# A change to a kernel

A Trainium2 kernel in raw Bass for eight cores. Each change is traced through the code before it is run; then its result is given, and at the end why.

## The inputs

From the reference program:

~~~python
D_MODEL = 1024
BATCH = 8
SEQ = 2048
DEPTH = 1
GRID_W = 64
MEM_LEN = 256
NA_HEADS = 8
NA_HEAD_DIM = 64
NA_WIDTH = NA_HEADS * NA_HEAD_DIM
NA_KH_MAX = 8
NA_KW = 16
NA_QB = 16
NA_KB = 32
HG_HEADS = 4
HG_KDIM = 128
HG_VDIM = 128
HG_QK = HG_HEADS * HG_KDIM
HG_V = HG_HEADS * HG_VDIM
HG_CHUNK = 64
MEM_HEADS = 4
MEM_HEAD_DIM = 128
MEM_WIDTH = MEM_HEADS * MEM_HEAD_DIM
N_BRANCH = 3
D_FF = 4 * D_MODEL
ALPHA = (2.0 * DEPTH) ** 0.25
BETA = (8.0 * DEPTH) ** -0.25
LN_EPS = 1e-5
RMS_EPS = 1e-6
_IN_SIZES = (NA_WIDTH, NA_WIDTH, NA_WIDTH, HG_QK, HG_V, HG_V, HG_QK, HG_QK, MEM_WIDTH, N_BRANCH * D_MODEL)
_IN_COL_SCALE = (1.0, 1.0, BETA, 1.0, BETA, 1.0, 1.0, 1.0, 1.0, 1.0)
IN_COLS = sum(_IN_SIZES)
def setup_inputs(seed: int = 0) -> dict:
    key = jax.random.key(seed)
    ks = jax.random.split(key, 20)
    f32 = jnp.float32
    nrm = lambda k, shape, s: jax.random.normal(k, shape, f32) * s
    col_scale = jnp.asarray(np.concatenate([np.full(n, s, np.float32) for n, s in zip(_IN_SIZES, _IN_COL_SCALE)]))
    mem_kv_scale = jnp.concatenate([jnp.ones((MEM_WIDTH,), f32), jnp.full((MEM_WIDTH,), BETA, f32)])
    return {
        "x": nrm(ks[0], (BATCH, SEQ, D_MODEL), 1.0),
        "mem": nrm(ks[1], (BATCH, MEM_LEN, D_MODEL), 1.0),
        "ln_emb_g": 1.0 + nrm(ks[2], (D_MODEL,), 0.02),
        "ln_emb_b": nrm(ks[3], (D_MODEL,), 0.02),
        "w_in": nrm(ks[4], (DEPTH, D_MODEL, IN_COLS), D_MODEL ** -0.5) * col_scale,
        "na_rpb": nrm(ks[5], (DEPTH, NA_HEADS, 2 * NA_KH_MAX - 1, 2 * NA_KW - 1), 0.02),
        "hg_lb_logits": nrm(ks[6], (2, DEPTH + 1, HG_QK), 0.5),
        "hg_norm_g": 1.0 + nrm(ks[7], (DEPTH, HG_V), 0.02),
        "w_mem_kv": nrm(ks[8], (DEPTH, D_MODEL, 2 * MEM_WIDTH), D_MODEL ** -0.5) * mem_kv_scale,
        "w_branch_na": nrm(ks[9], (DEPTH, NA_WIDTH, D_MODEL), BETA * NA_WIDTH ** -0.5),
        "w_branch_hg": nrm(ks[10], (DEPTH, HG_V, D_MODEL), BETA * HG_V ** -0.5),
        "w_branch_mem": nrm(ks[11], (DEPTH, MEM_WIDTH, D_MODEL), BETA * MEM_WIDTH ** -0.5),
        "w_out": nrm(ks[12], (DEPTH, D_MODEL, D_MODEL), BETA * D_MODEL ** -0.5),
        "ln1_g": 1.0 + nrm(ks[13], (DEPTH, D_MODEL), 0.02),
        "ln1_b": nrm(ks[14], (DEPTH, D_MODEL), 0.02),
        "w_ff1": nrm(ks[15], (DEPTH, D_MODEL, D_FF), BETA * D_MODEL ** -0.5),
        "w_ff2": nrm(ks[16], (DEPTH, D_FF, D_MODEL), BETA * D_FF ** -0.5),
        "ln2_g": 1.0 + nrm(ks[17], (DEPTH, D_MODEL), 0.02),
        "ln2_b": nrm(ks[18], (DEPTH, D_MODEL), 0.02),
    }
~~~

## The kernel

This version passes the check below. Parts that the changes do not touch are left out, as marked.

~~~python
import numpy as np
from contextlib import ExitStack
import concourse.bass as bass
import concourse.mybir as mybir
from concourse.bass_utils import run_bass_kernel_spmd
F32 = mybir.dt.float32
BF16 = mybir.dt.bfloat16
AF = mybir.ActivationFunctionType
ALU = mybir.AluOpType
T = 2048
D = 1024
NT = 16
ALPHA = 2.0 ** 0.25
LN_EPS = 1e-5
RMS_EPS = 1e-6
NEG = -30000.0
class Arena:
    def __init__(self, big, cap_bytes):
        self.big = big
        self.cap = cap_bytes
    def at(self, off, shape, dt):
        n = 1
        for s in shape[1:]:
            n *= s
        esz = 4 if dt == F32 else 2
        assert off % 4 == 0
        assert off + n * esz <= self.cap, (off, shape, self.cap)
        ap = self.big[:, off // 2: off // 2 + n * esz // 2]
        if dt == F32:
            ap = ap.bitcast(F32)
        if len(shape) == 3:
            ap = ap.rearrange("p (a b) -> p a b", a=shape[1])
        elif len(shape) == 4:
            ap = ap.rearrange("p (a b c) -> p a b c", a=shape[1], b=shape[2])
        if shape[0] != 128:
            ap = ap[0:shape[0]]
        return ap
class Bump:
    def __init__(self, arena, lo, hi):
        self.a = arena
        self.lo = lo
        self.hi = hi
        self.top = lo
    def alloc(self, shape, dt):
        n = 1
        for s in shape[1:]:
            n *= s
        nbytes = n * (4 if dt == F32 else 2)
        nbytes = (nbytes + 63) // 64 * 64
        off = self.top
        assert off + nbytes <= self.hi, ("arena overflow", off, nbytes, self.hi)
        self.top += nbytes
        return self.a.at(off, shape, dt)
def _na_plan():
    rs = lambda r: int(np.clip(r - 4, 0, 24))
    plan = {}
    for j in range(16):
        lo = rs(2 * j) // 2
        hi = (rs(2 * j + 1) + 7) // 2
        plan[j] = list(range(lo, hi + 1))
    return plan
# ... lines 62 to 66 left out
    c0 = np.clip(qc - 8, 0, 48)
# ... lines 68 to 76 left out
def _na_tables(rpb):
# ... lines 78 to 97 left out
    return bias, mask
def _na_offsets(j):
    plan = _na_plan()
    chunks = plan[j]
    delta0 = chunks[0] - j
    boff = (delta0 + 3) * 128
    if 2 <= j <= 13:
        assert len(chunks) == 5 and delta0 == -2
        moff = 0
    else:
        moff = 640 + {0: 0, 1: 512, 14: 1024, 15: 1536}[j]
    return chunks, boff, moff
def _hg_masks():
    s = np.arange(128)[:, None]
    t = np.arange(128)[None, :]
    same = (s // 64) == (t // 64)
    mf = (same & (s <= t)).astype(np.float32)
    mb = (same & (s >= t)).astype(np.float32)
    return mf, mb
CAP = 211968
KB = 1024
class Eng:
    def __init__(self, e):
        self.e = e
        self.held = None
        self.passed = {}
    def wait_ge(self, sem, value):
        if value <= 0 or self.passed.get(sem.name, 0) >= value:
            return
        if self.held is not None:
            self.e.wait_ge(self.held[0], self.held[1])
        self.held = (sem, value)
        self.passed[sem.name] = value
    def go(self, ins, sem=None):
        if self.held is not None:
            ins._wait_ge(self.held[0], self.held[1])
            self.held = None
        if sem is not None:
            ins.then_inc(sem, 1)
    def dma(self, out, in_, sem):
        if self.held is not None:
            self.e.wait_ge(self.held[0], self.held[1])
            self.held = None
        self.e.dma_start(out=out, in_=in_).then_inc(sem, 16)
def build_program():
    nc = bass.Bass("TRN2", target_bir_lowering=False)
    def din(name, shape):
        return nc.dram_tensor(name, list(shape), F32, kind="ExternalInput").ap()
# ... lines 146 to 165 left out
    y_d = nc.dram_tensor("y", [T, D], F32, kind="ExternalOutput").ap()
    with ExitStack() as stack:
        big = stack.enter_context(nc.sbuf_tensor("big", [128, CAP // 2], BF16))
        pp = [stack.enter_context(nc.psum_tensor(f"pp{i}", [128, 1024], F32)) for i in range(4)]
        A = Arena(big, CAP)
        pe, act, dve, pool, sp = Eng(nc.tensor), Eng(nc.scalar), Eng(nc.vector), Eng(nc.gpsimd), Eng(nc.sync)
        def bank(k):
            return pp[k // 2][:, (k % 2) * 512:(k % 2) * 512 + 512]
        def sem(name):
            return stack.enter_context(nc.semaphore(name))
        def wsrc(ap):
            return ap.rearrange("(c p) n -> p c n", p=128)
        cb = Bump(A, 0, 12 * KB)
        ident = cb.alloc([128, 128], F32)
        hgm = cb.alloc([128, 2, 128], F32)
        lbl = cb.alloc([128, 16], F32)
# ... lines 182 to 184 left out
        hgn = cb.alloc([128, 4], F32)
        identb = cb.alloc([128, 128], BF16)
        epsln = cb.alloc([128, 1], F32)
        epsrms = cb.alloc([128, 1], F32)
        lnsm = [cb.alloc([128, 32], F32) for _ in range(6)]
        rec_s = [cb.alloc([128, 8], F32) for _ in range(4)]
        scanm = cb.alloc([128, 1024], BF16)
# ... lines 192 to 195 left out
        RA, RB, RC, RD, TOP = 20 * KB, 52 * KB, 100 * KB, 132 * KB, CAP
        x0T = A.at(RA, [128, 8, T], BF16)
        NX = 8
        xs = [A.at(RB + 4 * KB * i, [128, D], F32) for i in range(NX)]
        xb = [A.at(RB + 37 * KB + 2 * KB * i, [128, D], BF16) for i in range(4)]
        y_naT = A.at(RB, [128, 4, T], BF16)
        y_hgT = A.at(RB + 16 * KB, [128, 4, T], BF16)
        y_memT = A.at(RB + 32 * KB, [128, 4, T], BF16)
        ph = Bump(A, RC, TOP)
        wbuf = [ph.alloc([128, 8, 640], BF16) for _ in range(2)]
        ph_mark = ph.top
        qT = ph.alloc([128, 4, T], BF16)
        kT = ph.alloc([128, 4, T], BF16)
        vaug = ph.alloc([128, 16, 8, 66], BF16)
        namask = ph.alloc([128, 2688], F32)
        nabias = [ph.alloc([128, 896], F32) for _ in range(2)]
        sc = [ph.alloc([128, 640], F32) for _ in range(3)]
        pT = [ph.alloc([128, 640], BF16) for _ in range(3)]
        yst = ph.alloc([128, 16, 128], F32)
        wna = [A.at(RC, [128, 8, 512], BF16), A.at(RC + 8 * KB, [128, 8, 512], BF16),
               yst.rearrange("p a b -> p (a b)").bitcast(BF16).rearrange("p (a b) -> p a b", a=8)]
        nx = Bump(A, RB + 16 * KB, RB + 48 * KB)
        Bh = [nx.alloc([128, 2688], BF16) for _ in range(4)]
        ystraw = nx.alloc([128, 16, 2, 66], F32)
        recn = lnsm[5][:, 0:32].rearrange("p (j h o) -> p j h o", j=16, h=2)
        HGQ, HGF, HGB, HGO = 0, 1, 2, 3
        hp = Bump(A, RC, TOP)
        whs = [hp.alloc([128, 8, 128], BF16) for _ in range(4)]
        whv = A.at(hp.top, [128, 8, 512], BF16)
        sogT = hp.alloc([128, T], F32)
        vh = hp.alloc([128, 16, 512], BF16)
        vblk = hp.alloc([128, 16, 256], BF16)
        q32 = hp.alloc([128, T], F32)
        sK = hp.alloc([128, T], F32)
        GI = hp.alloc([128, T], F32)
# ... lines 231 to 244 left out
        junk = hz.alloc([128, 4, 128], BF16)
        ph.top = ph_mark
        memst = [ph.alloc([128, D], F32) for _ in range(2)]
        memT = ph.alloc([128, 8, 256], BF16)
        kmT = ph.alloc([128, 4, 256], BF16)
        vma = ph.alloc([128, 2, 4, 130], BF16)
        qmT = ph.alloc([128, 4, T], BF16)
        pm = [ph.alloc([128, 8, 512], BF16) for _ in range(2)]
        ystm = [ph.alloc([128, 512], F32) for _ in range(2)]
        mergedT = A.at(RC, [128, 8, T], BF16)
        wout = A.at(RD, [128, 8, D], BF16)
# ... lines 256 to 273 left out
        NXB = 2
        x1b = [hr.alloc([128, D], BF16), A.at(148 * KB, [128, D], BF16)]
        NG, NL = 8, 3
        d_const, d_gb = sem("d_const"), sem("d_gb")
        g_eps, v_lb, a_lb, v_om = sem("g_eps"), sem("v_lb"), sem("a_lb"), sem("v_om")
        d_x0 = [sem(f"d_x0_{i}") for i in range(NX)]
        d_id, v_g0, v_x0 = sem("d_id"), sem("v_g0"), sem("v_x0")
        v_st0, v_ag0, a_sq0, v_rc0, v_nm0 = (sem(n) for n in ("v_st0", "v_ag0", "a_sq0", "v_rc0", "v_nm0"))
        a_ln0, p_tr0, a_x0T = sem("a_ln0"), sem("p_tr0"), sem("a_x0T")
        d_wna = [sem(f"d_wna{i}") for i in range(3)]
        d_mask, d_nab = sem("d_mask"), [sem("d_nab0"), sem("d_nab1")]
        g_ones, p_naw, a_nae, g_bias = sem("g_ones"), sem("p_naw"), sem("a_nae"), sem("g_bias")
        p_sc, v_sc, a_pT, p_av, a_av = (sem(n) for n in ("p_sc", "v_sc", "a_pT", "p_av", "a_av"))
        v_rcn, v_yst, p_yna, a_yna = (sem(n) for n in ("v_rcn", "v_yst", "p_yna", "a_yna"))
        d_whs, d_whv = [sem(f"d_whs{i}") for i in range(4)], sem("d_whv")
        g_scm, p_hgw, a_hge, g_idb = sem("g_scm"), sem("p_hgw"), sem("a_hge"), sem("g_idb")
        a_G, g_K, v_I, a_X, v_kt, a_E, v_qt, g_eT = (sem(n) for n in (
            "a_G", "g_K", "v_I", "a_X", "v_kt", "a_E", "v_qt", "g_eT"))
        g_vz, d_vb, p_T, a_T, p_kv, v_R, g_S = (sem(n) for n in ("g_vz", "d_vb", "p_T", "a_T", "p_kv", "v_R", "g_S"))
        p_A, v_At, p_o, a_sq, a_rl1, a_rsd, a_on, p_yT, v_y3 = (sem(n) for n in (
            "p_A", "v_At", "p_o", "a_sq", "a_rl1", "a_rsd", "a_on", "p_yT", "v_y3"))
        d_wkv, d_wmq, d_mem = [sem("d_wk"), sem("d_wv")], sem("d_wmq"), [sem("d_mem0"), sem("d_mem1")]
# ... lines 296 to 314 left out
                start_order.append(("t", 4 + r // 2))
        for tb in range(1, 4):
            for r in range(12):
                start_order.append(("p", tb, r))
                if r % 3 == 2 and tb < 3:
                    start_order.append(("t", 4 * tb + 4 + r // 3))
        na_order = [x[1:] for x in start_order if x[0] == "p"]
        def na_group(tb, r):
            return na_order.index((tb, r))
        na_heads = [(hb, h, j) for hb in range(4) for h in (2 * hb, 2 * hb + 1) for j in range(NT)]
        HV0, HV1 = 10, 6
        def hg_index(kind, h, n):
            if kind == "v":
                return 8 + n if n < HV0 else 12 + n
            if kind == HGO:
                return 28 + 16 * h + n + (4 if h < 3 else 0)
            if h == 0:
                return {HGQ: 0, HGF: 4, HGB: 8 + HV0}[kind] + n
            return 28 + 16 * (h - 1) + {HGF: 0, HGQ: 8, HGB: 12}[kind] + n
# ... lines 334 to 336 left out
        def hg_slot(i):
            b = (7 - i) // 2 if i < 8 else (i - 8) // 2
            return b, (i - (6 - 2 * b) if i < 8 else 2 + i - (8 + 2 * b))
        def hg_cols(ap, b):
            return ap.rearrange("p (s n) -> p s n", s=8)[:, 3 - b:5 + b:2 * b + 1, :]
        def half_of(d, j):
            return j if d == 0 else 1 - j
        def H2(ap, hv):
            return ap[:, hv * 1024:(hv + 1) * 1024]
        def Q(ap, qr):
            return ap[:, qr * 512:(qr + 1) * 512]
        def resid_at(n):
            if n in (30, 31):
                return n - 23
            return n // 4 if n % 4 == 2 and n < 28 else None
        tail_order = []
        for i in range(NT + 2):
# ... lines 354 to 381 left out
        def lncol(slot, c, n=1):
            return lnsm[slot][:, c:c + n]
        def sp_program():
# ... lines 385 to 396 left out
            for h in range(8):
                sp.wait_ge(g_bias, 5 * (h - 1))
                sp.dma(nabias[h % 2], nab_d[h], d_nab[h % 2])
            for h in range(4):
# ... lines 401 to 414 left out
            for i in range(NT):
# ... lines 416 to 420 left out
                if i == 9:
                    sp.dma(g1, lnp_d[2:3, :].to_broadcast([128, D]), d_g1)
                    sp.dma(b1, lnp_d[3:4, :].to_broadcast([128, D]), d_g1)
                sp.dma(x1[i], x_d[i * 128:(i + 1) * 128, :], d_x1[i])
            sp.wait_ge(v_r3, 16)
            sp.dma(g2, lnp_d[4:5, :].to_broadcast([128, D]), d_g2)
            sp.dma(b2, lnp_d[5:6, :].to_broadcast([128, D]), d_g2)
            for i in range(NT):
                sp.wait_ge(v_out, i + 1)
                sp.dma(y_d[i * 128:(i + 1) * 128, :], x1[i], d_y)
            sp.e.wait_ge(d_y, 16 * NT)
        def pool_program():
# ... lines 433 to 435 left out
            for blk in (2, 0, 1):
                if blk == 0:
                    pool.wait_ge(d_id, 16)
                    pool.go(e.tensor_copy(out=identb, in_=ident), g_idb)
                pool.dma(wna[blk].rearrange("p c n -> p (c n)"), w_na_d[blk], d_wna[blk])
            pool.go(e.memset(vaug[:, :, :, 64:66], 1.0), g_ones)
            pool.wait_ge(v_x0, 16)
            pool.wait_ge(p_tr0, 16)
            pool.wait_ge(d_mask, 16)
            for h in range(8):
                pool.wait_ge(d_nab[h % 2], 16 * (h // 2 + 1))
                pool.wait_ge(v_sc, 16 * (h - 3))
                if h >= 2:
                    pool.wait_ge(p_sc, 16 * (h - 2) + 2)
                for (m0, m1, b0) in ((0, 640, 128), (640, 1152, 384), (1152, 1664, 256), (1664, 2176, 128),
                                     (2176, 2688, 0)):
                    pool.go(e.tensor_tensor(out=Bh[h % 4][:, m0:m1], in0=namask[:, m0:m1],
                                            in1=nabias[h % 2][:, b0:b0 + (m1 - m0)], op=ALU.add), g_bias)
            pool.wait_ge(p_naw, 48)
            for kind in (HGQ, HGF):
                pool.dma(whs[kind].rearrange("p c n -> p (c n)"), w_hgs_d[0, kind], d_whs[kind])
            pool.dma(whv.rearrange("p c n -> p (c n)"), w_hgv_d, d_whv)
            for kind in (HGB, HGO):
                pool.dma(whs[kind].rearrange("p c n -> p (c n)"), w_hgs_d[0, kind], d_whs[kind])
            def load_w(kind, h):
                pool.wait_ge(p_hgw, hg_index(kind, h - 1, 3) + 1)
                pool.dma(whs[kind].rearrange("p c n -> p (c n)"), w_hgs_d[h, kind], d_whs[kind])
            def hg_K(h, d, qr):
                pool.wait_ge(a_G, 4 * (2 * h + d) + qr + 1)
                pool.wait_ge(v_om, 2)
                pool.go(e.tensor_scalar(out=Q(sK, qr), in0=Q(sK, qr), scalar1=nomv[:, d * 4 + h:d * 4 + h + 1],
                                        scalar2=omv[:, d * 4 + h:d * 4 + h + 1], op0=ALU.mult, op1=ALU.add), g_K)
            def hg_eT(h, d):
                pool.wait_ge(a_E, 2 * (2 * h + d) + 2)
                pool.wait_ge(g_S, 16 * (h - 1))
                ends = GI.rearrange("p (c s) -> p c s", c=32)
                src = ends[:, :, 63:64] if d == 0 else ends[:, ::-1, 0:1]
                pool.go(e.tensor_copy(out=eT[h % 2][d].rearrange("p (c o) -> p c o", o=1), in_=src), g_eT)
            pool.wait_ge(p_yna, 16)
            pool.wait_ge(a_yna, 16)
            pool.wait_ge(v_yst, 4)
            pool.go(e.memset(scanm, 1.0), g_scm)
            pool.wait_ge(g_scm, 1)
            pool.go(e.memset(scanm.rearrange("p (c s) -> p c s", c=16)[:, :, 0:1], 0.0), g_scm)
            pool.go(e.memset(vblk, 0.0), g_vz)
            for qr in range(4):
                hg_K(0, 0, qr)
            hg_eT(0, 0)
            for qr in range(4):
                hg_K(0, 1, qr)
            hg_eT(0, 1)
            for h in range(4):
                if h >= 1 and h < 3:
                    load_w(HGB, h + 1)
                    load_w(HGQ, h + 1)
# ... lines 491 to 494 left out
                for k in range(8):
                    n = 4 if k < 7 else 3
                    for d in range(2):
# ... lines 498 to 500 left out
                        pool.go(e.tensor_tensor(out=Sbf[d][:, 4 * k + 1:4 * k + 1 + n, :], in0=Rr[d][:, r0:r0 + n, :],
                                                in1=eT[h % 2][d][:, 4 * k:4 * k + n].unsqueeze(2).to_broadcast([128, n, 128]),
                                                op=ALU.mult), g_S)
                    if h + 1 < 4 and k in (4, 5):
                        hg_K(h + 1, 0, 2 * (k - 4))
                        hg_K(h + 1, 0, 2 * (k - 4) + 1)
# ... lines 507 to 543 left out
            def load_w1(g):
                pool.dma(w1[g % 2], wsrc(w_ff1_d[:, g * 512:(g + 1) * 512]), d_w1[g % 2])
            def load_w2(g):
                pool.dma(w2[g % 3], wsrc(w_ff2_d[g * 512:(g + 1) * 512, :]), d_w2[g % 3])
# ... lines 548 to 562 left out
        def pe_program():
            e = nc.tensor
            def x0_T(i):
                bk = bank(6 + i % 2).bitcast(BF16)
                pe.wait_ge(g_idb, 1)
                pe.wait_ge(v_x0, i + 1)
                pe.wait_ge(a_x0T, i - 1)
                for kc in range(8):
                    pe.go(e.transpose(out=bk[:, kc * 128:(kc + 1) * 128], in_=xb[i % 4][:, kc * 128:(kc + 1) * 128],
                                      identity=identb), p_tr0 if kc == 7 else None)
            def na_proj(tb, r):
                g = na_group(tb, r)
# ... lines 575 to 588 left out
                if x[0] == "t":
                    x0_T(x[1])
                else:
                    na_proj(x[1], x[2])
            pe.wait_ge(a_nae, 48)
            pe.wait_ge(g_ones, 1)
            def scores(u):
                hb, h, j = na_heads[u]
                po = (h % 2) * 64
                chunks = _na_offsets(j)[0]
                pe.wait_ge(v_sc, u - 2)
                for ci, c in enumerate(chunks):
                    pe.go(e.matmul(out=pp[u % 3][:, ci * 128:(ci + 1) * 128],
                                   lhsT=kT[po:po + 64, hb, c * 128:(c + 1) * 128],
                                   rhs=qT[po:po + 64, hb, j * 128:(j + 1) * 128], start=True, stop=True),
                          p_sc if ci == len(chunks) - 1 else None)
            def weighted(u):
                hb, h, j = na_heads[u]
                chunks = _na_offsets(j)[0]
                pe.wait_ge(a_pT, u + 1)
                pe.wait_ge(a_av, u - 1)
                pe.wait_ge(a_yna, 4 * hb)
                for ci, c in enumerate(chunks):
                    pe.go(e.matmul(out=bank(6 + u % 2)[:, 0:66], lhsT=pT[u % 3][:, ci * 128:(ci + 1) * 128],
                                   rhs=vaug[:, c, h, :], start=(ci == 0), stop=(ci == len(chunks) - 1)),
                          p_av if ci == len(chunks) - 1 else None)
            for hb in range(4):
                u0 = 32 * hb
                for u in range(u0, u0 + 34):
                    if u < u0 + 32:
                        scores(u)
                    if u >= u0 + 2:
                        weighted(u - 2)
                for j4 in range(4):
                    n = 4 * hb + j4
                    bk = bank(6 + n % 2)
                    pe.wait_ge(v_yst, hb + 1)
                    pe.wait_ge(a_yna, n - 1)
                    for q in range(4):
                        pe.go(e.transpose(out=bk[:, q * 128:(q + 1) * 128], in_=yst[:, j4 * 4 + q, :], identity=ident),
                              p_yna if q == 3 else None)
            pe.wait_ge(a_yna, 16)
            def hg_proj(kind, h, n):
                G = hg_index(kind, h, n)
                bk = bank(G % 3)
                pe.wait_ge(a_hge, G - 2)
                if kind == "v":
                    pe.wait_ge(d_whv, 16)
                else:
                    pe.wait_ge(d_whs[kind], 16 * (h + 1))
                for kc in range(8):
                    if kind == "v":
                        m = e.matmul(out=bk, lhsT=x0T[:, kc, n * 128:(n + 1) * 128], rhs=whv[:, kc, :],
                                     start=(kc == 0), stop=(kc == 7))
                    else:
                        m = e.matmul(out=bk, lhsT=whs[kind][:, kc, :], rhs=x0T[:, kc, n * 512:(n + 1) * 512],
                                     start=(kc == 0), stop=(kc == 7))
                    pe.go(m, p_hgw if kc == 7 else None)
            def hg_T(h, b):
                if b == 1 and h >= 1:
                    pe.wait_ge(v_y3, 4 * h)
                elif b >= 1:
# ... lines 651 to 657 left out
                for s in range(4):
                    for d in range(2):
                        i = 4 * b + s if d == 0 else 15 - 4 * b - s
                        pe.go(e.transpose(out=bk[:, (2 * s + d) * 128:(2 * s + d + 1) * 128],
                                          in_=kt[h % 2][d][:, i * 128:(i + 1) * 128], identity=identb),
                              p_T if s == 3 and d == 1 else None)
            def hg_KV(h, n):
                pe.wait_ge(a_T, 4 * h + n // 4 + 1)
                pe.wait_ge(d_vb, 32 * (h + 1))
                if n < 2:
                    pe.wait_ge(v_At, 8 * h)
                else:
                    pe.wait_ge(v_R, 62 * h + 4 * (n - 1))
                for d in range(2):
                    i = n if d == 0 else 15 - n
                    pe.go(e.matmul(out=bank(3 + n % 2)[:, d * 256:(d + 1) * 256],
                                   lhsT=ktok[(n // 4) % 2][:, 2 * (n % 4) + d, :], rhs=vblk[:, i, :], start=True, stop=True),
                          p_kv if d == 1 else None)
# ... lines 676 to 708 left out
            def hg_yT(h, b):
                pe.wait_ge(a_on, 4 * h + b + 1)
                if b == 0:
                    pe.wait_ge(a_T, 4 * h + 4)
                elif b == 3 and h + 1 < 4:
                    pe.wait_ge(a_T, 4 * (h + 1) + 1)
                else:
                    pe.wait_ge(v_y3, 4 * h + b)
                for q in range(4):
                    pe.go(e.transpose(out=bank(5)[:, q * 128:(q + 1) * 128], in_=on[:, q, :], identity=ident),
                          p_yT if q == 3 else None)
# ... lines 720 to 877 left out
        def act_program():
            e = nc.scalar
            def copy(out, in_, s, func=AF.Copy, scale=1.0):
                act.go(e.activation(out=out, in_=in_, func=func, scale=scale), s)
            act.wait_ge(g_eps, 2)
            def ln0_sqrt(i):
                act.wait_ge(v_ag0, i + 1)
                act.go(e.activation(out=lnst[:, i, 2:3], in_=lnst[:, i, 1:2], func=AF.Sqrt, bias=epsln[:, 0:1],
                                    scale=1.0), a_sq0)
            def x0_evict(i):
                act.wait_ge(p_tr0, i + 1)
                copy(x0T[:, :, i * 128:(i + 1) * 128], bank(6 + i % 2).bitcast(BF16).rearrange("p (a b) -> p a b", a=8),
                     a_x0T)
            def na_evict(tb, r):
                g = na_group(tb, r)
                act.wait_ge(p_naw, g + 1)
                bk = bank(g % 6)
                if r < 8:
                    copy((qT if r < 4 else kT)[:, r % 4, tb * 512:(tb + 1) * 512], bk, a_nae,
                         scale=(0.125 if r < 4 else 1.0))
                else:
                    copy(vaug[:, 4 * tb + r - 8, :, 0:64], bk.rearrange("p (h d) -> p h d", h=8), a_nae)
            ln0_sqrt(0)
            for x in start_order:
                if x[0] == "t":
                    if x[1] + 1 < NT:
                        ln0_sqrt(x[1] + 1)
                    x0_evict(x[1])
                else:
                    na_evict(x[1], x[2])
            act.wait_ge(v_lb, 1)
            act.go(e.activation(out=lbv, in_=lbv, func=AF.Sigmoid), a_lb)
            for hb in range(4):
                u0 = 32 * hb
                for u in range(u0, u0 + 34):
                    if u < u0 + 32:
                        n = len(_na_offsets(na_heads[u][2])[0])
                        act.wait_ge(v_sc, u + 1)
                        act.wait_ge(p_av, u - 2)
                        copy(pT[u % 3][:, 0:n * 128], sc[u % 3][:, 0:n * 128], a_pT, func=AF.Exp)
                    if u >= u0 + 2:
                        k = u - 2
                        act.wait_ge(p_av, k + 1)
                        act.wait_ge(v_yst, hb)
                        copy(ystraw[:, na_heads[k][2], na_heads[k][1] % 2, :], bank(6 + k % 2)[:, 0:66], a_av)
                for j4 in range(4):
                    n = 4 * hb + j4
                    act.wait_ge(p_yna, n + 1)
                    copy(y_naT[:, hb, j4 * 512:(j4 + 1) * 512], bank(6 + n % 2), a_yna)
            def hg_evict(kind, h, n):
                G = hg_index(kind, h, n)
                act.wait_ge(p_hgw, G + 1)
                bk = bank(G % 3)
                if kind == "v":
                    copy(vh[:, n, :], bk, a_hge)
                elif kind == HGQ:
                    act.wait_ge(v_qt, 4 * h)
                    copy(Q(q32, n), bk, a_hge, func=AF.Silu)
                elif kind == HGO:
                    act.wait_ge(v_y3, 4 * h)
                    copy(Q(sogT, n), bk, a_hge, func=AF.Silu)
                else:
                    act.wait_ge(v_kt, 2 * (2 * h + (kind == HGB)))
                    copy(Q(sK, n), bk, a_hge, func=AF.Sigmoid)
            def hg_G(h, d, qr):
                col = d * 4 + h
                act.wait_ge(a_hge, hg_index(HGF if d == 0 else HGB, h, qr) + 1)
                act.wait_ge(v_om, 1)
                act.wait_ge(a_lb, 1)
                act.wait_ge(v_qt, 2 * (2 * h + d))
                act.wait_ge(g_eT, 2 * h + d)
                act.go(e.activation(out=Q(GI, qr), in_=Q(sK, qr), func=AF.Ln, bias=lbv[:, col:col + 1],
                                    scale=omv[:, col:col + 1]), a_G)
            def hg_X(h, d, j):
                n = 2 * (2 * h + d) + j
                act.wait_ge(v_I, n + 1)
                act.wait_ge(v_kt, n)
                copy(Xh, H2(GI, half_of(d, j)), a_X, func=AF.Exp, scale=-1.0)
            def hg_E(h, d, j):
                act.wait_ge(v_I, 2 * (2 * h + d) + j + 1)
                copy(H2(GI, half_of(d, j)), H2(GI, half_of(d, j)), a_E, func=AF.Exp)
            def hg_ktok(h, b):
                act.wait_ge(p_T, 4 * h + b + 1)
                act.wait_ge(p_kv, 16 * h + 4 * (b - 1))
                copy(ktok[b % 2].rearrange("p a n -> p (a n)"), bank(5).bitcast(BF16), a_T)
            def hg_norm(h, b):
                B = 4 * h + b
# ... lines 965 to 1067 left out
            def relu(x):
                n = tail_cnt[x]
                act.wait_ge(p_f, n)
                act.wait_ge(v_h, n - 2)
                copy(rl[n % 2], bank(tail_bank[x]), a_rl, func=AF.Relu)
            def x1_evict(i):
                act.wait_ge(p_tr1, i + 1)
                copy(x1T[:, :, i * 128:(i + 1) * 128],
                     bank(tail_bank[("t", i)]).bitcast(BF16).rearrange("p (a b) -> p a b", a=8), a_x1T)
# ... lines 1077 to 1099 left out
        def dve_program():
            e = nc.vector
            def tt(out, in0, in1, op, s):
                dve.go(e.tensor_tensor(out=out, in0=in0, in1=in1, op=op), s)
            def ln_stats(src, slot, s_st, s_ag, n):
                dve.go(e.bn_stats(out=lncol(slot, 0, 6), in_=src[:, 0:512]))
                dve.go(e.bn_stats(out=lncol(slot, 6, 6), in_=src[:, 512:1024]), s_st)
                dve.wait_ge(s_st, n + 1)
                dve.go(e.bn_aggr(out=lncol(slot, 12, 2), in_=lncol(slot, 0, 12)), s_ag)
            def ln_scale(slot, rstd, nmr, s_sq, s_rc, s_nm, n):
                dve.wait_ge(s_sq, n + 1)
                dve.go(e.reciprocal(out=rstd, in_=lncol(slot, 14)), s_rc)
                dve.wait_ge(s_rc, n + 1)
                dve.go(e.tensor_scalar(out=nmr, in0=lncol(slot, 12), scalar1=rstd, scalar2=-1.0, op0=ALU.mult,
                                       op1=ALU.mult), s_nm)
            for i in range(NT):
                x, st = xs[i % NX], lnst[:, i, :]
# ... lines 1117 to 1122 left out
                dve.wait_ge(d_gb, 32)
                dve.go(e.scalar_tensor_tensor(out=x, in0=x, scalar=st[:, 0:1], in1=gbuf, op0=ALU.subtract, op1=ALU.mult),
                       v_g0)
                dve.wait_ge(a_sq0, i + 1)
                dve.go(e.reciprocal(out=st[:, 3:4], in_=st[:, 2:3]), v_rc0)
                dve.wait_ge(v_g0, i + 1)
                dve.wait_ge(v_rc0, i + 1)
                dve.wait_ge(p_tr0, i - 3)
                dve.go(e.scalar_tensor_tensor(out=xb[i % 4], in0=x, scalar=st[:, 3:4], in1=bbuf, op0=ALU.mult, op1=ALU.add),
                       v_x0)
            lbl3 = lbl.rearrange("p (d s h) -> p d s h", d=2, s=2)
            dve.wait_ge(d_const, 64)
            tt(lbv.rearrange("p (d h) -> p d h", d=2), lbl3[:, :, 0, :], lbl3[:, :, 1, :], ALU.subtract, v_lb)
            for hb in range(4):
                for u in range(32 * hb, 32 * hb + 32):
                    _, h, j = na_heads[u]
                    chunks, boff, moff = _na_offsets(j)
                    n = len(chunks) * 128
                    dve.wait_ge(p_sc, u + 1)
                    dve.wait_ge(g_bias, 5 * (h + 1))
                    dve.wait_ge(a_pT, u - 2)
                    tt(sc[u % 3][:, 0:n], pp[u % 3][:, 0:n], Bh[h % 4][:, moff:moff + n], ALU.add, v_sc)
                dve.wait_ge(a_av, 32 * (hb + 1))
                dve.go(e.reciprocal(out=recn, in_=ystraw[:, :, :, 64:65]), v_rcn)
                dve.wait_ge(v_rcn, hb + 1)
                dve.wait_ge(p_yna, 4 * hb)
                tt(yst.rearrange("p j (h d) -> p j h d", h=2), ystraw[:, :, :, 0:64], recn.to_broadcast([128, 16, 2, 64]),
                   ALU.mult, v_yst)
            dve.wait_ge(a_yna, 16)
            dve.wait_ge(a_lb, 1)
            dve.go(e.tensor_scalar(out=omv, in0=lbv, scalar1=-1.0, scalar2=1.0, op0=ALU.mult, op1=ALU.add), v_om)
            dve.go(e.tensor_scalar(out=nomv, in0=lbv, scalar1=1.0, scalar2=-1.0, op0=ALU.mult, op1=ALU.add), v_om)
            dve.wait_ge(g_scm, 2)
            def hg_scan(h, d, j):
                hv = half_of(d, j)
                for q in range(2):
                    dve.wait_ge(a_G, 4 * (2 * h + d) + (2 * hv + q + 1 if d == 0 else 4))
                    x = GI[:, hv * 1024 + q * 512:hv * 1024 + q * 512 + 512]
                    if d == 1:
                        x = x[:, ::-1]
                    dve.go(e.tensor_tensor_scan(out=x, data0=scanm[:, 0:512], data1=x, initial=0.0, op0=ALU.mult,
                                                op1=ALU.add), v_I if q == 1 else None)
            def hg_kt(h, d, j):
                hv = half_of(d, j)
                dve.wait_ge(a_X, 2 * (2 * h + d) + j + 1)
                dve.wait_ge(g_K, 4 * (2 * h + d) + (2 * hv + 2))
                tt(H2(kt[h % 2][d], hv), H2(sK, hv), Xh, ALU.mult, v_kt)
            def hg_qt(h, d, j):
                hv = half_of(d, j)
                dve.wait_ge(a_E, 2 * (2 * h + d) + j + 1)
                dve.wait_ge(a_hge, hg_index(HGQ, h, 2 * hv + 1) + 1)
                dve.wait_ge(p_o, 8 * (h - 1))
                tt(H2(qt[h % 2][d], hv), H2(q32, hv), H2(GI, hv), ALU.mult, v_qt)
            def hg_states(h, n):
                for si in range(2):
# ... lines 1178 to 1193 left out
            def hg_mask(h, m):
                dve.wait_ge(p_A, 8 * h + m + 1)
                dve.wait_ge(p_o, 8 * h + m - 1)
                dve.go(e.tensor_tensor(out=At[m % 2].rearrange("p s d n -> p s (d n)"),
                                       in0=bank(3 + m % 2).rearrange("p (s n) -> p s n", s=2),
                                       in1=hgm.rearrange("p a n -> p (a n)").unsqueeze(1).to_broadcast([128, 2, 256]),
                                       op=ALU.mult), v_At)
            def hg_y(h, b):
                dve.wait_ge(p_yT, 4 * h + b + 1)
                dve.wait_ge(a_hge, hg_index(HGO, h, 3) + 1)
                dve.go(e.scalar_tensor_tensor(out=hg_cols(y_hgT[:, h, :], b),
                                              in0=bank(5).rearrange("p (s n) -> p s n", s=2), scalar=hgn[:, h:h + 1],
                                              in1=hg_cols(sogT, b), op0=ALU.mult, op1=ALU.mult), v_y3)
# ... lines 1207 to 1248 left out
            def resid(k):
                dve.wait_ge(a_gs, 2)
                dve.wait_ge(d_x1[k], 16)
                dve.go(e.scalar_tensor_tensor(out=x1[k], in0=x1[k], scalar=lnst[:, k, 0:1], in1=gbuf, op0=ALU.subtract,
                                              op1=ALU.mult), v_rg)
                dve.wait_ge(v_rg, k + 1)
                dve.go(e.scalar_tensor_tensor(out=x1[k], in0=x1[k], scalar=lnst[:, k, 3:4], in1=bbuf, op0=ALU.mult,
                                              op1=ALU.add), v_r3)
            def ln_apply(i, g, b, s_ag, s_sq, s_rc, s_g, s_out):
                c = lnsm[i % 6]
                dve.wait_ge(s_ag, i + 1)
                dve.go(e.scalar_tensor_tensor(out=x1[i], in0=x1[i], scalar=c[:, 12:13], in1=g, op0=ALU.subtract,
                                              op1=ALU.mult), s_g)
                dve.wait_ge(s_sq, i + 1)
                dve.go(e.reciprocal(out=c[:, 15:16], in_=c[:, 14:15]), s_rc)
                dve.wait_ge(s_g, i + 1)
                dve.wait_ge(s_rc, i + 1)
                dve.go(e.scalar_tensor_tensor(out=x1[i], in0=x1[i], scalar=c[:, 15:16], in1=b, op0=ALU.mult, op1=ALU.add),
                       s_out)
# ... lines 1268 to 1280 left out
            def square(x):
                n = tail_cnt[x]
                _, g, fb, tb = x
                dve.wait_ge(a_rl, n)
                if g >= 3:
                    dve.wait_ge(p_y, 32 * (g - 2))
                tt(hT[g % 3][:, fb, tb * 512:(tb + 1) * 512], bank(tail_bank[x]), rl[n % 2], ALU.mult, v_h)
            def add_y(x):
                n = tail_cnt[x]
                _, g, i, hf = x
                xa = x1[i][:, hf * 512:(hf + 1) * 512]
                bk = bank(tail_bank[x])
                dve.wait_ge(p_y, n)
                if g == 0:
                    dve.go(e.scalar_tensor_tensor(out=xa, in0=xa, scalar=ALPHA, in1=bk, op0=ALU.mult, op1=ALU.add), v_y)
                else:
                    dve.wait_ge(v_y, n - 32)
                    tt(xa, bk, xa, ALU.add, v_y)
# ... lines 1299 to 1336 left out
_PROG = {}
# ... lines 1338 to 1391 left out
~~~

## The check

Each version is built for the chip and then run in the instruction-level simulator with its race detector on. The run must end, and the outputs must be finite and agree with the reference within bounds. A version can fail by a data race, a semaphore race, a deadlock, NaN or inf, wrong values, a read of memory that it has not written, or a refusal by the build. The simulator fills memory that was never written with NaN and refuses most reads of bytes that still belong to an earlier tile.

## Change 1, to the kernel above

~~~diff
--- before.py
+++ after.py
@@ -209,15 +209,14 @@
         vaug = ph.alloc([128, 16, 8, 66], BF16)
         namask = ph.alloc([128, 2688], F32)
         nabias = [ph.alloc([128, 896], F32) for _ in range(2)]
-        sc = [ph.alloc([128, 640], F32) for _ in range(3)]
+        yb = [ph.alloc([128, 256], BF16) for _ in range(2)]
+        rcn = [ph.alloc([128, 4], F32) for _ in range(2)]
         pT = [ph.alloc([128, 640], BF16) for _ in range(3)]
         yst = ph.alloc([128, 16, 128], F32)
         wna = [A.at(RC, [128, 8, 512], BF16), A.at(RC + 8 * KB, [128, 8, 512], BF16),
                yst.rearrange("p a b -> p (a b)").bitcast(BF16).rearrange("p (a b) -> p a b", a=8)]
         nx = Bump(A, RB + 16 * KB, RB + 48 * KB)
         Bh = [nx.alloc([128, 2688], BF16) for _ in range(4)]
-        ystraw = nx.alloc([128, 16, 2, 66], F32)
-        recn = lnsm[5][:, 0:32].rearrange("p (j h o) -> p j h o", j=16, h=2)
         HGQ, HGF, HGB, HGO = 0, 1, 2, 3
         hp = Bump(A, RC, TOP)
         whs = [hp.alloc([128, 8, 128], BF16) for _ in range(4)]
@@ -283,7 +282,7 @@
         d_wna = [sem(f"d_wna{i}") for i in range(3)]
         d_mask, d_nab = sem("d_mask"), [sem("d_nab0"), sem("d_nab1")]
         g_ones, p_naw, a_nae, g_bias = sem("g_ones"), sem("p_naw"), sem("a_nae"), sem("g_bias")
-        p_sc, v_sc, a_pT, p_av, a_av = (sem(n) for n in ("p_sc", "v_sc", "a_pT", "p_av", "a_av"))
+        p_sc, a_pT, p_av = (sem(n) for n in ("p_sc", "a_pT", "p_av"))
         v_rcn, v_yst, p_yna, a_yna = (sem(n) for n in ("v_rcn", "v_yst", "p_yna", "a_yna"))
         d_whs, d_whv = [sem(f"d_whs{i}") for i in range(4)], sem("d_whv")
         g_scm, p_hgw, a_hge, g_idb = sem("g_scm"), sem("p_hgw"), sem("a_hge"), sem("g_idb")
@@ -321,7 +320,7 @@
         na_order = [x[1:] for x in start_order if x[0] == "p"]
         def na_group(tb, r):
             return na_order.index((tb, r))
-        na_heads = [(hb, h, j) for hb in range(4) for h in (2 * hb, 2 * hb + 1) for j in range(NT)]
+        na_heads = [(hb, h, j) for hb in range(4) for j in range(NT) for h in (2 * hb, 2 * hb + 1)]
         HV0, HV1 = 10, 6
         def hg_index(kind, h, n):
             if kind == "v":
@@ -444,9 +443,8 @@
             pool.wait_ge(d_mask, 16)
             for h in range(8):
                 pool.wait_ge(d_nab[h % 2], 16 * (h // 2 + 1))
-                pool.wait_ge(v_sc, 16 * (h - 3))
-                if h >= 2:
-                    pool.wait_ge(p_sc, 16 * (h - 2) + 2)
+                if h >= 4:
+                    pool.wait_ge(p_sc, 32 * ((h - 4) // 2 + 1))
                 for (m0, m1, b0) in ((0, 640, 128), (640, 1152, 384), (1152, 1664, 256), (1664, 2176, 128),
                                      (2176, 2688, 0)):
                     pool.go(e.tensor_tensor(out=Bh[h % 4][:, m0:m1], in0=namask[:, m0:m1],
@@ -471,9 +469,9 @@
                 ends = GI.rearrange("p (c s) -> p c s", c=32)
                 src = ends[:, :, 63:64] if d == 0 else ends[:, ::-1, 0:1]
                 pool.go(e.tensor_copy(out=eT[h % 2][d].rearrange("p (c o) -> p c o", o=1), in_=src), g_eT)
-            pool.wait_ge(p_yna, 16)
-            pool.wait_ge(a_yna, 16)
-            pool.wait_ge(v_yst, 4)
+            pool.wait_ge(p_yna, 32)
+            pool.wait_ge(a_yna, 32)
+            pool.wait_ge(v_yst, 32)
             pool.go(e.memset(scanm, 1.0), g_scm)
             pool.wait_ge(g_scm, 1)
             pool.go(e.memset(scanm.rearrange("p (c s) -> p c s", c=16)[:, :, 0:1], 0.0), g_scm)
@@ -595,39 +593,42 @@
             def scores(u):
                 hb, h, j = na_heads[u]
                 po = (h % 2) * 64
-                chunks = _na_offsets(j)[0]
-                pe.wait_ge(v_sc, u - 2)
+                chunks, _, moff = _na_offsets(j)
+                n = len(chunks) * 128
+                pe.wait_ge(a_pT, u - 2)
+                pe.wait_ge(g_bias, 5 * (h + 1))
+                for c0 in range(0, n, 512):
+                    c1 = min(n, c0 + 512)
+                    pe.go(e.matmul(out=pp[u % 3][:, c0:c1], lhsT=identb, rhs=Bh[h % 4][:, moff + c0:moff + c1], start=True,
+                                   stop=False))
                 for ci, c in enumerate(chunks):
                     pe.go(e.matmul(out=pp[u % 3][:, ci * 128:(ci + 1) * 128],
                                    lhsT=kT[po:po + 64, hb, c * 128:(c + 1) * 128],
-                                   rhs=qT[po:po + 64, hb, j * 128:(j + 1) * 128], start=True, stop=True),
+                                   rhs=qT[po:po + 64, hb, j * 128:(j + 1) * 128], start=False, stop=(ci >= 3)),
                           p_sc if ci == len(chunks) - 1 else None)
             def weighted(u):
                 hb, h, j = na_heads[u]
                 chunks = _na_offsets(j)[0]
                 pe.wait_ge(a_pT, u + 1)
-                pe.wait_ge(a_av, u - 1)
-                pe.wait_ge(a_yna, 4 * hb)
+                pe.wait_ge(a_yna, u // 4 - 1)
                 for ci, c in enumerate(chunks):
-                    pe.go(e.matmul(out=bank(6 + u % 2)[:, 0:66], lhsT=pT[u % 3][:, ci * 128:(ci + 1) * 128],
+                    pe.go(e.matmul(out=bank(6 + (u // 4) % 2)[:, (u % 4) * 66:(u % 4) * 66 + 66],
+                                   lhsT=pT[u % 3][:, ci * 128:(ci + 1) * 128],
                                    rhs=vaug[:, c, h, :], start=(ci == 0), stop=(ci == len(chunks) - 1)),
                           p_av if ci == len(chunks) - 1 else None)
-            for hb in range(4):
-                u0 = 32 * hb
-                for u in range(u0, u0 + 34):
-                    if u < u0 + 32:
-                        scores(u)
-                    if u >= u0 + 2:
-                        weighted(u - 2)
-                for j4 in range(4):
-                    n = 4 * hb + j4
-                    bk = bank(6 + n % 2)
-                    pe.wait_ge(v_yst, hb + 1)
-                    pe.wait_ge(a_yna, n - 1)
-                    for q in range(4):
-                        pe.go(e.transpose(out=bk[:, q * 128:(q + 1) * 128], in_=yst[:, j4 * 4 + q, :], identity=ident),
-                              p_yna if q == 3 else None)
-            pe.wait_ge(a_yna, 16)
+            def y_T(b):
+                pe.wait_ge(v_yst, b + 1)
+                for q in range(2):
+                    pe.go(e.transpose(out=bank(6 + b % 2).bitcast(BF16)[:, 768 + q * 128:896 + q * 128],
+                                      in_=yb[b % 2][:, q * 128:(q + 1) * 128], identity=identb), p_yna if q == 1 else None)
+            for u in range(128 + 4):
+                if u < 128:
+                    scores(u)
+                if 2 <= u < 130:
+                    weighted(u - 2)
+                if u >= 6 and u % 4 == 2:
+                    y_T((u - 6) // 4)
+            pe.wait_ge(a_yna, 32)
             def hg_proj(kind, h, n):
                 G = hg_index(kind, h, n)
                 bk = bank(G % 3)
@@ -907,23 +908,18 @@
                     na_evict(x[1], x[2])
             act.wait_ge(v_lb, 1)
             act.go(e.activation(out=lbv, in_=lbv, func=AF.Sigmoid), a_lb)
-            for hb in range(4):
-                u0 = 32 * hb
-                for u in range(u0, u0 + 34):
-                    if u < u0 + 32:
-                        n = len(_na_offsets(na_heads[u][2])[0])
-                        act.wait_ge(v_sc, u + 1)
-                        act.wait_ge(p_av, u - 2)
-                        copy(pT[u % 3][:, 0:n * 128], sc[u % 3][:, 0:n * 128], a_pT, func=AF.Exp)
-                    if u >= u0 + 2:
-                        k = u - 2
-                        act.wait_ge(p_av, k + 1)
-                        act.wait_ge(v_yst, hb)
-                        copy(ystraw[:, na_heads[k][2], na_heads[k][1] % 2, :], bank(6 + k % 2)[:, 0:66], a_av)
-                for j4 in range(4):
-                    n = 4 * hb + j4
-                    act.wait_ge(p_yna, n + 1)
-                    copy(y_naT[:, hb, j4 * 512:(j4 + 1) * 512], bank(6 + n % 2), a_yna)
+            def y_evict(b):
+                hb, _, j = na_heads[4 * b]
+                act.wait_ge(p_yna, b + 1)
+                copy(y_naT[:, hb, j * 128:(j + 2) * 128], bank(6 + b % 2).bitcast(BF16)[:, 768:1024], a_yna)
+            for u in range(128):
+                n = len(_na_offsets(na_heads[u][2])[0])
+                act.wait_ge(p_sc, u + 1)
+                act.wait_ge(p_av, u - 2)
+                copy(pT[u % 3][:, 0:n * 128], pp[u % 3][:, 0:n * 128], a_pT, func=AF.Exp)
+                if u >= 7 and u % 4 == 3:
+                    y_evict((u - 7) // 4)
+            y_evict(31)
             def hg_evict(kind, h, n):
                 G = hg_index(kind, h, n)
                 act.wait_ge(p_hgw, G + 1)
@@ -1133,22 +1129,15 @@
             lbl3 = lbl.rearrange("p (d s h) -> p d s h", d=2, s=2)
             dve.wait_ge(d_const, 64)
             tt(lbv.rearrange("p (d h) -> p d h", d=2), lbl3[:, :, 0, :], lbl3[:, :, 1, :], ALU.subtract, v_lb)
-            for hb in range(4):
-                for u in range(32 * hb, 32 * hb + 32):
-                    _, h, j = na_heads[u]
-                    chunks, boff, moff = _na_offsets(j)
-                    n = len(chunks) * 128
-                    dve.wait_ge(p_sc, u + 1)
-                    dve.wait_ge(g_bias, 5 * (h + 1))
-                    dve.wait_ge(a_pT, u - 2)
-                    tt(sc[u % 3][:, 0:n], pp[u % 3][:, 0:n], Bh[h % 4][:, moff:moff + n], ALU.add, v_sc)
-                dve.wait_ge(a_av, 32 * (hb + 1))
-                dve.go(e.reciprocal(out=recn, in_=ystraw[:, :, :, 64:65]), v_rcn)
-                dve.wait_ge(v_rcn, hb + 1)
-                dve.wait_ge(p_yna, 4 * hb)
-                tt(yst.rearrange("p j (h d) -> p j h d", h=2), ystraw[:, :, :, 0:64], recn.to_broadcast([128, 16, 2, 64]),
-                   ALU.mult, v_yst)
-            dve.wait_ge(a_yna, 16)
+            for b in range(32):
+                av = bank(6 + b % 2)[:, 0:264].rearrange("p (u d) -> p u d", u=4)
+                dve.wait_ge(p_av, 4 * b + 4)
+                dve.go(e.reciprocal(out=rcn[b % 2].unsqueeze(2), in_=av[:, :, 64:65]), v_rcn)
+                dve.wait_ge(v_rcn, b + 1)
+                dve.wait_ge(p_yna, b - 1)
+                tt(yb[b % 2].rearrange("p (u d) -> p u d", u=4), av[:, :, 0:64],
+                   rcn[b % 2].unsqueeze(2).to_broadcast([128, 4, 64]), ALU.mult, v_yst)
+            dve.wait_ge(a_yna, 32)
             dve.wait_ge(a_lb, 1)
             dve.go(e.tensor_scalar(out=omv, in0=lbv, scalar1=-1.0, scalar2=1.0, op0=ALU.mult, op1=ALU.add), v_om)
             dve.go(e.tensor_scalar(out=nomv, in0=lbv, scalar1=1.0, scalar2=-1.0, op0=ALU.mult, op1=ALU.add), v_om)
~~~

### Trace

1. The hunks in order.
 - Allocations: `sc` goes; `yb` (2 × [128,256] BF16) and `rcn` (2 × [128,4] F32) come in; `ystraw` and `recn` go.
 - Semaphores: `v_sc` and `a_av` go.
 - `na_heads`: `h` becomes the innermost index.
 - Pool: the bias guard becomes `p_sc`, and the end waits become 32.
 - PE: the bias is added by an identity matmul in `scores`, four units share bank 6 or 7, and `y_T` is added.
 - ACT: Exp reads `pp` directly, and `y_evict` is added.
 - DVE: the addition loop becomes 32 blocks of reciprocal and multiply.

2. Space. `sc` took 3 × 2560 = 7680 bytes. `yb` takes 1024 and `rcn` 128, so `pT` and `yst` move down by 6528 bytes. From 120 KiB: qT and kT reach 152 KiB, then vaug (16896), namask (10752) and nabias (7168) end at 190464. `yb` and `rcn` end at 191616, `pT` at 195456, `yst` at 203648, below 211968. `yst` now serves only as `wna[2]`, and no other printed buffer of this phase touches it.

3. Does the bias matmul produce what DVE used to add? `lhsT=identb`, `rhs=Bh[h % 4][:, moff+c0:moff+c1]` gives `identb.T @ Bh`, which is Bh in the same [key, query] layout. For n=640 the pieces are 0:512 (one bank) and 512:640 (the second bank of `pp`). For n=512 there is one piece. `moff+n` reaches at most 640+1536+512 = 2688, the width of Bh. Both operands are bf16, and 512 moving columns is legal. `identb` is covered by `pe.wait_ge(g_idb, 1)` in `x0_T`.

4. Written bits. Each piece has `start=True`, which clears its own bank and sets bits on all its columns. Scores then have `start=False`; chunks 0..3 add in the first bank and chunk 4 in the second. The Trainium skill's PSUM page says that a matmul without the first flag adds where the bit is set, so the sum is bias plus score. Could `stop=(ci >= 3)` leave a group open? Chunk 3 is the last matmul into bank one and chunk 4 the last into bank two, and that page says the last flag has no effect on hardware.

5. Row tiles. The bias matmul uses all 128 rows, a score uses 64 at `po`. They overlap in rows and write the same bank. Two scores with different `po` belong to adjacent units, in different `pp` tiles. No pair of disjoint row tiles shares a bank.

6. Reuse of `pp[u % 3]`. `pe.wait_ge(a_pT, u - 2)`: at u=3 this is 1, so Exp(0) has read pp[0]; at u=64, 62 covers Exp(61); at u=127, 125 covers Exp(124). Exp(u) waits `p_sc` u+1, set on the last score matmul. ACT reads up to 640 fp32 across two banks, both owned by that unit. The first units follow `a_nae` 48, so the projection banks are free.

7. `pT`. Exp(u) waits `p_av` u-2, so weighted(u-3) is done. `weighted` waits `a_pT` u+1. Both directions close.

8. Bh. Pool h=4 overwrites Bh[0], and waits `p_sc` 32*((4-4)//2+1)=32, the end of units 0..31, which hold heads 0 and 1. h=5 also waits 32; h=6 and h=7 wait 64, after heads 2 and 3. The reader waits `g_bias` 5*(h+1): 5, 10 at u=0,1 and 35, 40 at u=96,97. Removing the earlier throttle for h=2,3 leaves first writes to Bh[2] and Bh[3], whose range RB+16 KiB..RB+37 KiB held only `xs`, covered by `v_x0` 16. Could this cycle? u=64 needs head 4, which needs unit 31 only, so it cannot.

9. Packed banks. Unit u writes columns (u%4)*66..+66 of bank 6+(u//4)%2. Each group starts with a clear of the bank's bits, but the preceding unit's group has finished, and data survives a clear. Four units end at column 264. `y_T` writes bf16 768..1024, fp32 columns 384..512, so nothing overlaps. A 2-byte transpose there has unit step and even length, so each pair is an aligned word.

10. Bank handover. Block b+2 reuses block b's bank and waits `a_yna` b+1, meaning evict b is done. Evict b waits `p_yna` b+1, y_T(b) waits `v_yst` b+1, and DVE's multiply waited `p_av` 4b+4. Block 0 to 2: weighted(8) waits 1. Block 31: weighted(124) waits 30, evicts 0..29. While DVE, PE transpose or ACT touches block b's bank, PE's weighted goes to the other bank. No collision appears.

11. `rcn` and `yb`. `v_rcn` b+1 orders the multiply after the reciprocal on DVE. Is overwriting rcn[b%2] ordered after multiply b-2? Reciprocal b waits `p_av` 4b+4, weighted(4b) waited `a_yna` b-1, which follows `v_yst` b-1. `yb` waits `p_yna` b-1, so y_T(b-2) has read it. The multiply has one PSUM input and one SBUF input; column 64 was set to 1.0 and PE waits `g_ones`.

12. Placement. Block b holds (j,h0),(j,h1),(j+1,h0),(j+1,h1). Columns 0:128 of `yb` are tile j with both heads, 128:256 are tile j+1. After transposing, `y_naT[:, hb, j*128:(j+2)*128]` receives exactly those. `na_heads[4*b]` has even j, and 16 tiles make 8 blocks per hb, so no block crosses hb.

13. Progress. y_T(0) is issued at u=6, after weighted(4); y_evict(0) follows Exp(7), which needs scores(7) and weighted(4). weighted(8) at u=10 needs that evict; Exp(8) and later are not needed for it. In general weighted(4b+8) at u=4b+10 needs only Exp up to 4b+7. At the end, weighted(127) is at u=129, y_T(31) at u=130, and ACT closes with `y_evict(31)`. Totals: `p_yna`, `a_yna`, `v_yst` are 32, `p_av` and `p_sc` 128.

14. Transition to the next phase. PE, Pool and DVE wait `a_yna` 32, and Pool also `p_yna` and `v_yst` 32; ACT's last evict waits `p_yna` 32. So the overlays `vblk`, `vh` and `scanm` start after every reader. `whs` and `whv` lie at 100..116 KiB, below qT, as before. `y_naT` overwrites early `xs`, ordered by ACT's wait on `p_tr0` 16. Unseen parts of `sp_program` and `pool_program` might hold an old count, and nothing printed shows one.

15. Weighing. The riskiest access is the shared bank 6/7, written by weighted and by transposes and read by DVE and ACT; `pe.wait_ge(a_yna, u // 4 - 1)` with the chain through `p_yna` and `v_yst` closes it. The bias accumulation closes by the bits. No fault was found, so the forecast is a pass, with the remaining doubt in the omitted lines.

Verdict before the run: it passes the check (chance of passing: 88 in 100).

### Result

The version passed the check.

## Why change 1 passed

A near version failed with a data race:

~~~text
PsumBankConflict: PSUM bank conflict (core 0): Activation READ(pp3) and the earlier PE WRITE(pp3) both use PSUM bank 7, partitions 0-31, and nothing orders them: the earlier instruction is PE instruction #2018 and engine Activation is only synchronized with PE instructions through #2016.
Prior Instruction I-2586 :  PE Matmult out=[dt.bfloat16@pp3_set+1920:[[2048, 128], [1, 128]]] in=[dt.bfloat16@big_set+928:[[105984, 128], [1, 128]], dt.bfloat16@big_set+95616:[[105984, 128], [1, 128]]] start_tensor_calc=True stop_tensor_calc=True is_transpose=True tile_size=(128, 128) tile_position=(0, 0)  update:S[p_yna]++1
[cut]
~~~

From that version to this one:

~~~diff
--- before.py
+++ after.py
@@ -629,5 +629,4 @@
                 if u >= 6 and u % 4 == 2:
                     y_T((u - 6) // 4)
-            y_T(31)
             pe.wait_ge(a_yna, 32)
             def hg_proj(kind, h, n):
~~~

The likeliest break is bank 6 or 7, written by `weighted` and `y_T` and read by DVE and ACT. `y_evict(31)` waits `p_yna` 32, so it is safe only if the 32nd increment marks the last PE write to bank 7 before `pe.wait_ge(a_yna, 32)`. The loop `for u in range(128 + 4)` calls `y_T` at u = 6, 10, ..., 130, which is 32 calls; `y_T(31)` comes at u = 130, and nothing on PE writes bank 7 before `pe.wait_ge(a_yna, 32)`. Earlier banks are kept by `pe.wait_ge(a_yna, u // 4 - 1)`.

The near version also called `y_T(31)` after the loop. The message's write is at bf16 element 1920 of pp3, that is 1024 + 768 + 128: the q = 1 half in bank 7. Its operand at element 95616 is byte 191232, the second half of `yb[1]`. ACT is synchronized through #2016, two PE instructions earlier: the loop's own q = 1 transpose, which raised `p_yna` to 32. #2018 is the repeated q = 1 transpose, and no wait of ACT up to the read in `y_evict(31)` covers it.

The deciding rule, from the PSUM page and the message: two engines on one bank and quadrant need an order, and a wait does not cover what the other engine issues after the increment that it counts. On a chip such an overlap can raise a collision error (not run).

The trace in hindsight. The forecast was right. Steps 10 and 13 decided it: the handover chain, and `y_T(31)` issued at u = 130 with a total of 32.

Step 5, "No pair of disjoint row tiles shares a bank", is false: units 0 (po 0) and 3 (po 64) share `pp[0]`; `pe.wait_ge(a_pT, u - 2)`, 1 at u = 3, orders them.

Step 8 gives Bh[2] and Bh[3] the "range RB+16 KiB..RB+37 KiB"; they begin at RB+26.5 KiB.

Step 13, "needs only Exp up to 4b+7", is false: `weighted(4b+8)` waits `a_pT` 4b+9, so Exp(4b+8). No cycle follows: what that Exp needs from PE, `scores(4b+8)`, `weighted(4b+5)` and, through evict b before it on ACT, `y_T(b)`, is issued earlier in PE's order.

Step 14 calls `scanm` an overlay, which is false by the printed code: it is allocated from `cb`, apart from this phase's buffers. Step 14 also left old counts in omitted lines open; the pass settles that for the simulator.

To carry over. When blocks are packed into shared PSUM banks and the transposes move into a software-pipelined loop, count the calls at the loop's last trips against the final wait, and check that no later write to the bank follows the increment that the reader waits for unless that write first waits for the reader.
